# A change to a kernel

A Trainium2 kernel in raw Bass. Each change is traced through the code before it is run; then its result is given, and at the end why.

## The inputs

From the reference program:

~~~python
D_MODEL = 2048
BATCH = 1
SEQ = 256
DEPTH = 2
MIX_WIDTH = D_MODEL
N_MIXERS = 4
GROUP_WIDTH = MIX_WIDTH // N_MIXERS
FN_HEADS = 4
FN_HEAD_DIM = GROUP_WIDTH // FN_HEADS
S5_GROUP_CH = 16
S5_GROUPS = GROUP_WIDTH // S5_GROUP_CH
S5_STATE = 64
HEAD_DIM = 128
ATT_HEADS = GROUP_WIDTH // HEAD_DIM
KV_HEADS = ATT_HEADS // 2
Q_BLOCK = 128
GRID_W = 64
ROPE_THETA = 10000.0
AXIS_ROT_DIM = HEAD_DIM // 2
RW_HEAD_DIM = 64
RW_HEADS = GROUP_WIDTH // RW_HEAD_DIM
RW_DECAY_LORA = 32
RW_AICL_LORA = 32
RW_GATE_LORA = 96
RW_GN_EPS = 64e-5
PEER_HEADS = 8
PEER_KEY_DIM = 128
PEER_HALF = PEER_KEY_DIM // 2
PEER_N_KEYS = 128
PEER_EXPERTS = PEER_N_KEYS * PEER_N_KEYS
PEER_TOPK = 16
PEER_CHUNK = 128
NORM_EPS = 1e-6
COL_SIZES = (GROUP_WIDTH, GROUP_WIDTH, ATT_HEADS * HEAD_DIM, KV_HEADS * HEAD_DIM,
             KV_HEADS * HEAD_DIM, GROUP_WIDTH, GROUP_WIDTH, GROUP_WIDTH, GROUP_WIDTH)
PROJ_WIDTH = sum(COL_SIZES)
kernel_name = 'hymba_style_hybrid_encoder_peer'
~~~

The reference program's inputs, by name, type and shape:

~~~text
x: float32 [1, 256, 2048]
norm_mix: float32 [2, 2048]
w_in: float32 [2, 2048, 4096]
fourier_w: float32 [2, 512, 512]
s5_lam_re: float32 [2, 2, 32, 64]
s5_lam_im: float32 [2, 2, 32, 64]
s5_log_step: float32 [2, 2, 32]
s5_b_re: float32 [2, 2, 32, 64, 16]
s5_b_im: float32 [2, 2, 32, 64, 16]
s5_c_re: float32 [2, 2, 32, 16, 64]
s5_c_im: float32 [2, 2, 32, 16, 64]
s5_d: float32 [2, 32, 16]
s5_w_glu: float32 [2, 512, 512]
attn_q_norm: float32 [2, 128]
attn_k_norm: float32 [2, 128]
rwkv_mu: float32 [2, 4, 2, 512]
rwkv_w0: float32 [2, 2, 512]
rwkv_w1: float32 [2, 2, 512, 32]
rwkv_w2: float32 [2, 2, 32, 512]
rwkv_a0: float32 [2, 2, 512]
rwkv_a1: float32 [2, 2, 512, 32]
rwkv_a2: float32 [2, 2, 32, 512]
rwkv_g1: float32 [2, 512, 96]
rwkv_g2: float32 [2, 96, 512]
rwkv_k_k: float32 [2, 512]
rwkv_k_a: float32 [2, 512]
rwkv_r_k: float32 [2, 8, 64]
rwkv_ln_w: float32 [2, 512]
rwkv_ln_b: float32 [2, 512]
branch_norm: float32 [2, 2048]
w_out: float32 [2, 2048, 2048]
norm_ffn: float32 [2, 2048]
peer_w_query: float32 [2, 2048, 1024]
peer_sub_keys: float32 [2, 8, 2, 128, 64]
peer_u: float32 [2, 16384, 2048]
peer_v: float32 [2, 16384, 2048]
~~~

## The kernel

This version passes the check below. Parts that the changes do not touch are left out, as marked.

~~~python
import math
from contextlib import ExitStack
import numpy as np
import concourse.bass as bass
from concourse import mybir
P = 128
F32 = mybir.dt.float32
U32 = mybir.dt.uint32
ALU = mybir.AluOpType
ACT = mybir.ActivationFunctionType
AX = mybir.AxisListType
DEPTH, SEQ, D = 2, 256, 2048
TB = SEQ // P
KT = D // P
GW = 512
GT = GW // P
# ... lines 17 to 47 left out
for _name, _n in (("norm_mix", 16), ("norm_ffn", 16), ("mu", 32), ("w0", 8), ("a0", 8), ("k_k", 4), ("k_a", 4),
                  ("r_k", 4), ("ln_w", 4), ("ln_b", 4), ("branch", 16), ("s5_d", 4), ("q_norm", 1), ("k_norm", 1)):
# ... lines 50 to 53 left out
def constants(mixing):
    p = np.arange(P)[:, None]
    q = np.arange(P)[None, :]
    parts = {"ident": p == q, "ones": np.ones((P, P)), "heads": p // RH == q // RH}
# ... lines 58 to 67 left out
    sq = np.concatenate([2 * np.pi * (p + b * P) * t[None, :] / SEQ for b in range(TB)], 1).reshape(P, TB, SEQ)
    parts["dft_seq"] = np.concatenate([np.cos(sq), -np.sin(sq)], 2).reshape(P, TB * 2 * SEQ)
# ... lines 70 to 79 left out
    parts["eps"] = np.full((P, 1), NORM_EPS)
# ... lines 81 to 91 left out
    def __call__(self, instruction, sem=None, wait=True):
# ... lines 93 to 97 left out
def build(nc, t, out):
    _, where = constants(False)
    whole = ExitStack()
    with whole:
# ... lines 102 to 106 left out
        def sb(stack, name, shape, dt=F32):
            return stack.enter_context(nc.sbuf_tensor(name, shape, dt))
# ... lines 109 to 115 left out
        def c(name, a=None, b=None):
            lo, hi = where[name]
            return consts[:, lo if a is None else lo + a:hi if b is None else lo + b]
        def col(name, i=0, n=1):
            at = ROWS[name][0] + i
            return pcol[:, at:at + n]
# ... lines 122 to 134 left out
        with nc.Fori(0, DEPTH) as layer:
            rw = ExitStack()
            ycT = sb(rw, "ycT", [P, 16, SEQ])
# ... lines 138 to 141 left out
            mixers(nc, t, layer, sem, sb, ps, c, col, x, pcol, mus, mixT, rwT, ycT)
            mix.close()
            arena = sb(rw, "arena", [P, 9 * 1024])
            bank = ps(rw, "bank", [P, 8, 512])
            out_w = {"place": arena[:, 0:8192].rearrange("p (i k n) -> p i k n", i=2, k=HALF_K),
                     "in": [sem(f"out_w_in{i}") for i in range(2)], "used": sem("out_w_used")}
            rwkv(nc, t, layer, sem, sb, bank, c, col, mus, rwT, ycT, arena, out_w)
# ... lines 149 to 151 left out
            at = lambda name, shape, kb: nc.alloc_sbuf_tensor_at(name, shape, F32, offset=low + kb * KB)
            query = {"w": at("query_w", [P, WRING, KT, P], 56), "skT": at("skT", [P, PEER_H, KEYS], 4),
                     "sk": at("rt_sk", [P, PEER_H, 2, KEYS // 2], 0), "squares": at("rt_squares", [P, GW], 8),
                     "rms": sb(rw, "rms", [P, 3, TB]), "w_in": [sem(f"query_in{i}") for i in range(WRING)]}
            hT = [ycT[:, 4 * g:4 * g + 4] for g in range(4)]
            route(nc, t, layer, sem, sb, bank, c, col, x, ycT, hT, query, out_w)
# ... lines 158 to 176 left out
def mixers(nc, t, layer, sem, sb, ps, c, col, x, pcol, mus, mixT, rwT, ycT):
# ... lines 178 to 189 left out
    with ExitStack() as st:
# ... lines 191 to 211 left out
        y = ycT[:, 4:8, :]
        bank = ps(st, "pj_bank", [P, 8, 512])
# ... lines 214 to 223 left out
        S = arena[:, 0:2048].rearrange("p (h b n) -> p h b n", h=4, b=TB)
# ... lines 225 to 233 left out
        ROW_SRC = [("norm_mix", t["norm_mix"]), ("norm_ffn", t["norm_ffn"]), ("mu", t["rwkv_mu"]), ("w0", t["rwkv_w0"]),
                   ("a0", t["rwkv_a0"]), ("k_k", t["rwkv_k_k"]), ("k_a", t["rwkv_k_a"]), ("r_k", t["rwkv_r_k"]),
                   ("ln_w", t["rwkv_ln_w"]), ("ln_b", t["rwkv_ln_b"]), ("branch", t["branch_norm"]),
                   ("s5_d", t["s5_d"]), ("q_norm", t["attn_q_norm"]), ("k_norm", t["attn_k_norm"])]
        with nc.Block() as block:
# ... lines 239 to 273 left out
            def _(pe):
                mmul, tr = nc.tensor.matmul, nc.tensor.transpose
# ... lines 276 to 289 left out
                def parts(first, count):
                    for part in range(first, min(first + count, PARTS * len(PIECES))):
                        n, r = divmod(part, PARTS)
                        m, kh = divmod(r, 2)
# ... lines 294 to 297 left out
                        for k in range(8 * kh, 8 * kh + 8):
                            mm = mmul(pj_bank[:, n % 2, m * SEQ:m * SEQ + SEQ], piece[:, n % 2, k, m * P:m * P + P],
                                      hT[:, k, :], start=(m == 0 and k == 0), stop=(k == KT - 1), skip_group_check=True)
# ... lines 301 to 318 left out
                def drive(i, half):
# ... lines 320 to 322 left out
                    for j in (2 * half, 2 * half + 1):
                        for part in range(2):
                            mm = mmul(bu[:, j, part * SEQ:part * SEQ + SEQ], BT[32 * j:32 * j + 32, part, d * 4 + ct, :],
                                      mixT[32 * j:32 * j + 32, T_B + ct, :], start=(part == 0), stop=True,
                                      skip_group_check=True)
                    mm.then_inc(bu_mm, 1)
                def read_out(i, half):
# ... lines 330 to 333 left out
                    for j in (2 * half, 2 * half + 1):
                        for part in range(2):
                            mm = mmul(yb[32 * j:32 * j + 32, 0:SEQ], CT[:, part, d * 4 + ct, 32 * j:32 * j + 32],
                                      work[:, part, j * SEQ:j * SEQ + SEQ], start=(d == 0 and part == 0),
                                      stop=(d == 1 and part == 1), skip_group_check=True)
# ... lines 339 to 357 left out
                for g in range(3):
                    o = begin()
                    end(mmul(o, c("ones"), flat(qb)[:, g * 512:g * 512 + 512], start=True, stop=True))
                pe.wait_ge(tables_in, 16)
                for h_ in range(4):
                    o = begin()
                    for b in range(TB):
                        mm = mmul(o[:, b * 256:b * 256 + 256], mixT[:, T_A + h_, b * P:b * P + P], mt("dft_ch"),
                                  start=(b == 0), stop=True, skip_group_check=True)
# ... lines 367 to 369 left out
                for g in range(3):
                    o = begin()
                    end(mmul(o, mt("rot"), flat(qk)[:, g * 512:g * 512 + 512], start=True, stop=True))
# ... lines 373 to 379 left out
                for hp in range(2):
                    o = begin()
                    for e in range(2):
                        for b in range(TB):
                            for part in range(2):
                                at = (b * 2 + part) * SEQ
                                mm = mmul(o[:, e * 256:e * 256 + 256], Z[:, 2 * hp + e, b, part * P:part * P + P],
                                          mt("dft_seq", at, at + SEQ), start=(e == 0 and b == 0 and part == 0),
                                          stop=(b == 1 and part == 1), skip_group_check=True)
                    end(mm)
                pe.wait_ge(rope_ready, 1)
                for h_ in range(4):
                    o = begin()
                    for b in range(TB):
                        mm = mmul(o[:, b * 256:b * 256 + 256], qa[:, h_, b * P:b * P + P], qa[:, 4 + h_ // 2, :],
                                  start=(b == 0), stop=True, skip_group_check=True)
# ... lines 396 to 398 left out
                for mp in range(2):
                    o = begin()
                    for e in range(2):
                        for k in range(GT):
                            m = 2 * mp + e
                            mm = mmul(o[:, e * 256:e * 256 + 256], wf[:, k, m * P:m * P + P], fT[:, k, :],
                                      start=(e == 0 and k == 0), stop=(k == GT - 1), skip_group_check=True)
# ... lines 406 to 417 left out
                for mp in range(2):
                    for e in range(2):
                        m = 2 * mp + e
                        for k in range(GT):
                            mm = mmul(bank[:, 4 + mp, e * 256:e * 256 + 256], wglu[:, k, m * P:m * P + P], y[:, k, :],
                                      start=(e == 0 and k == 0), stop=(k == GT - 1), skip_group_check=True)
                    mm.then_inc(glu_mm, 1)
                pe.wait_ge(unit_out, 23)
                for hp in range(2):
                    o = begin()
                    for e in range(2):
                        h_ = 2 * hp + e
                        for k in range(TB):
                            mm = mmul(o[:, e * 256:e * 256 + 256], vt[:, k, h_ // 2, :], PT_[:, h_, k, :],
                                      start=(e == 0 and k == 0), stop=(k == 1), skip_group_check=True)
# ... lines 433 to 435 left out
            def _(act):
                do = Steps(act, act_own)
                A = nc.scalar
                for b in range(TB):
                    do(A.activation(work[:, 0:2, :].rearrange("p a n -> p (a n)"), x[:, b, :], ACT.Square,
                                    accum_out=ssq[:, b:b + 1]))
                    do(A.activation(ssq[:, 2 + b:3 + b], ssq[:, b:b + 1], ACT.Sqrt, scale=1.0 / D, bias=c("eps")), rms_ready)
# ... lines 443 to 475 left out
                for g in range(3):
                    take(flat(qa)[:, g * 512:g * 512 + 512], ACT.Sqrt, scale=1.0 / HEAD, bias=c("eps"))
# ... lines 478 to 488 left out
                for h_ in range(4):
                    for b in range(TB):
                        i = 2 * h_ + b
                        do(A.activation(Pr[:, h_, b, :], S[:, h_, b, :], ACT.Exp, scale=SCALE,
                                        bias=st8[:, 1, i:i + 1], accum_out=st8[:, 2, i:i + 1]), exps_ready, wait=False)
                for mp in range(2):
                    take(flat(ycT[:, 2 * mp:2 * mp + 2]))
# ... lines 496 to 501 left out
                for hp in range(2):
                    take(flat(ycT[:, 8 + 2 * hp:10 + 2 * hp]))
# ... lines 504 to 548 left out
            def _(dve):
                do = Steps(dve, dve_own)
                V = nc.vector
                for b in range(TB):
                    dve.wait_ge(rms_ready, b + 1)
                    do(V.reciprocal(ssq[:, 4 + b:5 + b], ssq[:, 2 + b:3 + b]))
# ... lines 555 to 564 left out
                for b in range(TB):
                    for q in range(4):
                        dve.wait_ge(hT_mm, 4 * b + q + 1)
                        do(V.tensor_tensor(hT[:, 4 * q:4 * q + 4, b * P:b * P + P],
                                           bank[:, 4 * b + q, :].rearrange("p (k s) -> p k s", k=4),
                                           col("norm_mix", 4 * q, 4).unsqueeze(2).to_broadcast([P, 4, P]), ALU.mult),
# ... lines 571 to 575 left out
                mu = col("mu", 0, 32).rearrange("p (i s g) -> p i s g", i=4, s=2)
# ... lines 577 to 609 left out
                do(V.reciprocal(v[:, 13], v[:, 13]))
# ... lines 611 to 630 left out
                def finish(i):
                    ct = order[i][0]
                    do(V.scalar_tensor_tensor(y[:, ct, :], mixT[:, T_B + ct, :], col("s5_d", ct), yb[:, 0:SEQ],
# ... lines 634 to 670 left out
                do(V.reciprocal(qa, qa))
                for i in range(6):
                    do(V.scalar_tensor_tensor(qk[:, i, :], mixT[:, T_Q + i, :], col("q_norm" if i < 4 else "k_norm"),
# ... lines 674 to 684 left out
                do(V.reciprocal(st8[:, 3], st8[:, 2]))
                p8 = Pr.rearrange("p h b n -> p (h b) n")
                do(V.tensor_tensor(p8, p8, st8[:, 3].unsqueeze(2).to_broadcast([P, 8, SEQ]), ALU.mult), prob_ready)
                for i in range(GT):
                    token_shift(nc, do, col, mus, rwT, ycT[:, 12 + i, :], 3, i)
                dve.wait_ge(glu_out, 2)
                do(V.tensor_tensor(flat(y), flat(y), sig, ALU.mult))
def token_shift(nc, do, col, mus, rwT, dst, kind, i):
    V, src = nc.vector, rwT[:, 4 * kind + i, :]
    do(V.tensor_scalar(dst, src, mus[:, 4 * kind + i:4 * kind + i + 1], None, ALU.mult))
    do(V.scalar_tensor_tensor(dst[:, 1:], src[:, :-1], col("mu", 8 * kind + i), dst[:, 1:], ALU.mult, ALU.add))
    do(V.scalar_tensor_tensor(dst[:, :-1], src[:, 1:], col("mu", 8 * kind + 4 + i), dst[:, :-1], ALU.mult, ALU.add))
OUT_PIECES = [(n, kh) for kh in range(2) for n in range(4)]
# ... lines 698 to 700 left out
def out_piece(nc, t, layer, out_w, engine, i):
    n, kh = OUT_PIECES[i]
    engine.dma_start(out_w["place"][:, i % 2], t["w_out"][layer][kh * HALF_K * P:(kh + 1) * HALF_K * P, n * GW:(n + 1) * GW]
                     .rearrange("(k p) n -> p k n", p=P)).then_inc(out_w["in"][i % 2], 16)
def out_products(nc, out_w, bank, pe, ycT, i, first, last):
    n, kh = OUT_PIECES[i]
    if first == 0:
        pe.wait_ge(out_w["in"][i % 2], 16 * (i // 2 + 1))
    for j in range(first, last):
        b, k = divmod(j, HALF_K)
        mm = nc.tensor.matmul(bank[:, out_bank(n) + b, :], ycT[:, kh * HALF_K + k, b * P:b * P + P], out_w["place"][:, i % 2, k, :],
                              start=(kh == 0 and k == 0), stop=(kh == 1 and k == HALF_K - 1), skip_group_check=True)
    if last == TB * HALF_K:
        mm.then_inc(out_w["used"], 1)
def rwkv(nc, t, layer, sem, sb, bank, c, col, mus, rwT, ycT, arena, out_w):
    both = lambda *names: [f"{n}{d}" for n in names for d in range(2)]
    PE_EV = (["trV"] + both("pa", "pc", "nn") + ["trA"] + both("vp", "sq2") + ["trB", "trK"]
             + both("sq4", "w2", "w4", "sq8", "w8", "x", "no", "z", "qy", "gh"))
    ACT_EV = ["trV", "trA"] + both("vp", "sq2") + ["trB", "trK"] + both("sq4", "sq8", "x", "no", "gh")
    DVE_EV = both("pa", "pc", "nn", "w2", "w4", "w8", "z", "qy", "gh")
# ... lines 721 to 723 left out
    up_mm, up_out, kq_ready, kq_mm, root_out, prepared = [sem("rw_" + n) for n in ("up_mm", "up_out", "kq", "kq_mm",
                                                                                  "kk_root", "prepared")]
    pe_ev, act_ev, dve_ev = sem("rw_pe"), sem("rw_act"), sem("rw_dve")
    state_mm, out_mm, state_ready, y_ready = sem("rw_state_mm"), sem("rw_out_mm"), sem("rw_state"), sem("rw_y_ready")
    norm_sq, norm_mm, norm_root = sem("rw_norm_sq"), sem("rw_norm_mm"), sem("rw_norm_root")
    stat_mm, root_ready, sqd_ready = sem("rw_stat_mm"), sem("rw_root"), sem("rw_sqd")
    dve_own, act_own, sq_d_ready = sem("rw_dve_own"), sem("rw_act_own"), sem("rw_sq_d")
    Q = 2 * GT
    with ExitStack() as st:
        w1 = sb(st, "rw_w1", [P, GT, P])
        g1 = sb(st, "rw_g1", [P, GT, 96])
        w2 = sb(st, "rw_w2", [P, GW])
        g2 = sb(st, "rw_g2", [96, GW])
        low = sb(st, "rw_low", [P, SEQ])
        lowg = sb(st, "rw_lowg", [96, SEQ])
        zs = ycT[:, 12:16, :]
# ... lines 740 to 753 stand in the diff
        R = sb(st, "rw_r", [P, 2, 4, P])
        mats = {n: arena[:, 1024 * i:1024 * i + 1024].rearrange("p (d j k) -> p d j k", d=2, j=4)
                for i, n in enumerate(("NT", "NTo", "Rb", "Aak", "Rk", "N", "N2T", "N2", "W"))}
        mats["N4T"], mats["N4"], mats["N8"] = mats["NT"], mats["N"], mats["N2T"]
        Yo = mats["N2"]
        Bt = sb(st, "rw_bt", [P, 2, TB, P])
        Kt = sb(st, "rw_kt", [P, 2, TB, P])
        Vt = sb(st, "rw_vt", [P, TB, P])
        G = sb(st, "rw_G", [P, NCH, Q, RH])
        QT = sb(st, "rw_QT", [P, Q, SEQ])
        yin = sb(st, "rw_yin", [P, GT, SEQ])
        bonus = sb(st, "rw_bonus", [P, GT, SEQ])
        gt = sb(st, "rw_gt", [P, GT, SEQ])
        S = arena[:, 8192:9216].rearrange("p (d q k) -> p d q k", d=2, q=Q)
        sq_d, rstd_d = spare, kq
# ... lines 769 to 773 left out
        with nc.Block() as block:
# ... lines 775 to 789 left out
                        sp.wait_ge(out_w["used"], i - 1)
                    out_piece(nc, t, layer, out_w, sp, i)
            @block.tensor
            def _(pe):
                mmul, tr = nc.tensor.matmul, nc.tensor.transpose
                pe.wait_ge(w_in, 80)
                for k in range(GT):
                    mmul(bank[:, 0, 0:SEQ], w1[:, k, :], zs[:, k, :], start=(k == 0), stop=(k == GT - 1))
                for k in range(GT):
                    mm = mmul(bank[0:96, 1, 0:SEQ], g1[:, k, :], zs[:, k, :], start=(k == 0), stop=(k == GT - 1))
                mm.then_inc(low_mm, 1)
                def head_sums(i, which):
                    pe.wait_ge(kq_ready, 2 * i + which + 1)
                    mmul(bank[:, 6 + which, 0:SEQ], c("heads"), kq[:], start=True, stop=True).then_inc(kq_mm, 1)
                pe.wait_ge(low_out, 3)
# ... lines 805 to 816 stand in the diff
                    for u in range(4):
# ... lines 818 to 824 stand in the diff
                    AR = ARs[:, i % 2]
                    dve = lambda name: pe.wait_ge(dve_ev, at(DVE_EV, i, name))
                    act = lambda name: pe.wait_ge(act_ev, at(ACT_EV, i, name))
                    ev = lambda mm: mm.then_inc(pe_ev, 1)
                    last = i == GT - 1
                    pe.wait_ge(prepared, i + 1)
                    for b in range(TB):
                        mm = tr(bank[:, 6, b * P:b * P + P], sv[:, b * P:b * P + P], c("ident"))
                    ev(mm)
                    if i:
                        pe.wait_ge(dve_ev, at(DVE_EV, i - 1, "gh1"))
                        pe.wait_ge(act_ev, at(ACT_EV, i - 1, "gh1"))
                    def pairs(d, left, banks):
                        for b in range(TB):
                            for e in range(2):
                                r = slice(RH * e, RH * e + RH)
                                mm = mmul(bank[:, banks[e], b * 256:b * 256 + 256], left[r, d, b * P:b * P + P],
                                          AR[r, d, b, :, :].rearrange("p a s -> p (a s)"), start=(b == 0), stop=True,
                                          skip_group_check=True)
                        ev(mm)
                    def product(d, b, left, right):
                        for j in range(4):
                            mm = mmul(bank[:, b, j * P:j * P + P], left[:, d, j, :], right[:, d, j, :],
                                      start=(j == 0), stop=True, skip_group_check=True)
                        return mm
                    pairs(0, BH, (0, 1))
                    pairs(1, BH, (2, 3))
                    pairs(0, KH, (4, 5))
                    dve("pa0")
                    pairs(1, KH, (0, 1))
                    for d in range(2):
                        dve(("pa1", "pc0")[d])
                        for b in range(TB):
                            for e in range(2):
                                r = slice(RH * e, RH * e + RH)
                                mm = mmul(bank[:, 2 + 2 * d + e, b * P:b * P + P], AR[r, d, b, 0, :], BH[r, d, b * P:b * P + P],
                                          start=(b == 0), stop=True, skip_group_check=True)
# ... lines 862 to 870 left out
                    for d in range(2):
                        for j in range(4):
                            e, b = divmod(j, 2)
                            mm = mmul(bank[:, d, j * RH:j * RH + RH], mats["Aak"][:, d, j, :],
                                      Vt[:, b, e * RH:e * RH + RH], start=(j == 0), stop=True, skip_group_check=True)
                        ev(mm)
                    for d in range(2):
                        dve(f"nn{d}")
                        product(d, 2 + 2 * d, mats["N"], mats["NT"])
                        ev(product(d, 3 + 2 * d, mats["NT"], mats["N"]))
                    turn("trB", 6, lambda d, b: BTc[:, d, b * P:b * P + P])
                    act("trA")
                    turn("trK", 7, lambda d, b: KTc[:, d, b * P:b * P + P])
                    for d in range(2):
                        act(f"sq2{d}")
                        product(d, 2 * d, mats["N2"], mats["N2T"])
# ... lines 887 to 895 stand in the diff
                        ev(product(d, d, mats["N4"], mats["W"]))
                    for d in range(2):
                        ev(product(d, 2 + d, mats["N4T"], mats["N4"]))
                    for d in range(2):
                        act(f"sq8{d}")
                        dve(f"w4{d}")
                        ev(product(d, 4 + d, mats["N8"], mats["W"]))
                    for d in range(2):
                        dve(f"w8{d}")
                        ev(product(d, d, mats["W"], R))
                    for d in range(2):
                        act(f"x{d}")
                        ev(product(d, 2 + d, mats["NTo"], R))
                    for d in range(2):
                        act(f"no{d}")
# ... lines 911 to 913 left out
                    for d in range(2):
                        dve(f"z{d}")
                        for b in range(TB):
                            for e in range(2):
                                j, rows = 2 * e + b, slice(RH * e, RH * e + RH)
                                mmul(bank[rows, d, b * P:b * P + P], R[:, d, j, RH:P], mats["Rb"][:, d, j, :],
                                     start=(b == 0), stop=True, skip_group_check=True)
                                mmul(bank[rows, d, 256 + b * P:384 + b * P], R[:, d, j, 0:RH], mats["Rb"][:, d, j, :],
                                     start=False, stop=False, skip_group_check=True)
                                mm = mmul(bank[rows, d, 256 + b * P:384 + b * P], Vt[:, b, e * RH:e * RH + RH],
                                          mats["Rk"][:, d, j, :], start=False, stop=True, skip_group_check=True)
                        ev(mm)
                    act("trK")
                    for d in range(2):
# ... lines 928 to 930 left out
                        for b in range(TB):
                            for e in range(2):
                                rows = slice(RH * e, RH * e + RH)
                                for step in ("G", "H: U", "H: V"):
                                    for q in range(CPB):
                                        j, k = 2 * e + b, slice(CH * q, CH * q + CH)
                                        o = bank[rows, 2 + q, b * P:b * P + P]
                                        if step == "G":
                                            mmul(o[:, 0:RH], R[k, d, j, RH:P], Bt[k, d, b, rows], start=(b == 0), stop=True,
                                                 skip_group_check=True)
                                        elif step == "H: U":
                                            mmul(o[:, RH:P], Bt[k, d, b, rows], R[k, d, j, 0:RH], start=False, stop=False,
                                                 skip_group_check=True)
                                        else:
                                            mm = mmul(o[:, RH:P], Kt[k, d, b, rows], Vt[k, b, rows], start=False, stop=True,
                                                      skip_group_check=True)
# ... lines 947 to 949 left out
                for n in range(NCH):
                    pe.wait_ge(state_ready, n + 1)
                    if n < NCH - 1:
                        for q in range(Q):
                            for e in range(2):
                                r = slice(RH * e, RH * e + RH)
                                mm = mmul(bank[r, 4 + n % 2, q * RH:q * RH + RH], G[r, n, q, :], S[r, n % 2, q, :],
                                          start=(q == 0), stop=True, skip_group_check=True)
                        mm.then_inc(state_mm, 1)
                    for q in range(Q):
# ... lines 960 to 962 left out
                        for e in range(2):
                            r = slice(RH * e, RH * e + RH)
                            mm = mmul(bank[r, 2 * d + i // 2, at_:at_ + CH], S[r, n % 2, q, :], QT[r, q, ch * CH:ch * CH + CH],
                                      start=(n == 0 and i % 2 == 0), stop=True, skip_group_check=True)
                    mm.then_inc(out_mm, 1)
                wo = lambda i, first, last: out_products(nc, out_w, bank, pe, ycT, i, first, last)
                wo(0, 0, 3)
                pe.wait_ge(y_ready, 1)
                for g in range(2):
                    mm = mmul(bank[:, 4 + g, :], c("heads"), flat(yin[:])[:, g * 512:g * 512 + 512], start=True, stop=True)
# ... lines 973 to 975 left out
                for g in range(2):
                    mm = mmul(bank[:, 4 + g, :], c("heads"), sqd[:, g * 512:g * 512 + 512], start=True, stop=True)
# ... lines 978 to 981 left out
                for k in range(GT):
                    mm = mmul(bank[:, 4, 0:SEQ], c("ones"), sq_d[:, k, :], start=(k == 0), stop=(k == GT - 1))
# ... lines 984 to 987 left out
            def _(act):
# ... lines 989 to 993 left out
                do(A.activation(lowg[:], bank[0:96, 1, 0:SEQ], ACT.Sigmoid), low_out)
                def kk_root(i):
                    act.wait_ge(kq_mm, 2 * i + 1)
                    do(A.activation(kk[:], bank[:, 6, 0:SEQ], ACT.Sqrt, bias=c("eps_kk")), root_out)
                for i in range(GT):
                    act.wait_ge(up_mm, i + 1)
                    for d in range(2):
                        do(A.activation(decay(i)[:, d], bank[:, d, 0:SEQ], ACT.Sigmoid, bias=col("w0", 4 * d + i)), up_out, wait=False)
                        do(A.activation(rate(i)[:, d], bank[:, 2 + d, 0:SEQ].rearrange("p (n k) -> p n k", n=4), ACT.Sigmoid,
                                        bias=col("a0", 4 * d + i)), up_out, wait=False)
                    do(A.copy(gt[:, i, :], bank[:, 4, 0:SEQ]), up_out, wait=False)
                    if i in (0, GT - 1):
                        q2 = QT[:, 0:2] if i == 0 else QT[:, 2:]
                        q2 = q2.rearrange("p q s -> p (q s)")
                        act.wait_ge(up_out, 5 if i == 0 else 21)
# ... lines 1009 to 1019 stand in the diff
                    pe("trV")
                    do(A.copy(flat(Vt[:]), bank[:, 6, 0:256]), act_ev, wait=False)
                    pe("trA")
                    src = bank[:, 7, :].rearrange("p (d b e k) -> p d b e k", d=2, b=TB, e=2)
                    dst = R[:, :, :, RH:P].rearrange("p d (e b) k -> p d b e k", e=2)
                    do(A.copy(dst[:, 0], src[:, 0]), wait=False)
                    do(A.copy(dst[:, 1], src[:, 1]), act_ev, wait=False)
                    for d in range(2):
                        pe(f"vp{d}")
                        do(A.copy(R[:, d, :, 0:RH], bank[:, d, 0:256].rearrange("p (j k) -> p j k", j=4)), act_ev, wait=False)
                    for d in range(2):
                        pe(f"sq2{d}")
                        do(A.copy(jk(mats["N2T"], d), bank[:, 2 + 2 * d, :]), wait=False)
                        do(A.copy(jk(mats["N2"], d), bank[:, 3 + 2 * d, :]), act_ev, wait=False)
                    pe("trB")
                    do(A.copy(Bt[:].rearrange("p d b k -> p (d b k)"), bank[:, 6, :]), act_ev, wait=False)
                    pe("trK")
                    do(A.copy(Kt[:].rearrange("p d b k -> p (d b k)"), bank[:, 7, :]), act_ev, wait=False)
                    for d in range(2):
                        pe(f"sq4{d}")
                        do(A.copy(jk(mats["N4T"], d), bank[:, 2 * d, :]), wait=False)
# ... lines 1041 to 1046 stand in the diff
                            do(A.copy(jk(dst, d), bank[:, b0 + d, :]), act_ev, wait=False)
                    for d in range(2):
                        act.wait_ge(dve_ev, at(DVE_EV, i, f"gh{d}"))
                        dst = H[:, ::-1, 2 * i + d, :] if d else H[:, :, 2 * i + d, :]
                        src = bank[:, 2:6, 0:256].rearrange("p q (b n) -> p b q n", b=TB)[:, :, :, RH:P]
                        do(A.copy(dst.rearrange("p (b q) k -> p b q k", b=TB), src), act_ev, wait=False)
                act.wait_ge(stat_mm, 2)
                do(A.activation(sqd, bank[:, 4:6, :].rearrange("p b n -> p (b n)"), ACT.Sqrt, scale=1.0 / RH,
                                bias=c("eps_gn")), root_ready)
                act.wait_ge(stat_mm, 3)
                do(A.activation(rstd_d[:], bank[:, 4, 0:SEQ], ACT.Sqrt, scale=1.0 / GW, bias=c("eps")), root_ready)
            @block.vector
            def _(dve):
                do = Steps(dve, dve_own)
                V = nc.vector
                shift = lambda dst, kind, i: token_shift(nc, do, col, mus, rwT, dst, kind, i)
                do(V.tensor_scalar(keep[:], col("k_a", 0, 4), -1.0, 1.0, ALU.mult, ALU.add), wait=False)
                do(V.memset(D1[:], 0.0))
                do(V.memset(Pe[:], 1.0))
# ... lines 1066 to 1070 left out
                def prepare_1(i):
                    shift(sr[:], 0, i)
                    shift(sk[:], 1, i)
                    shift(sv[:], 2, i)
                    do(V.scalar_tensor_tensor(kq[:], sk[:], col("k_k", i), sk[:], ALU.mult, ALU.mult))
                    do(V.tensor_scalar(kq[:], kq[:], col("k_k", i), None, ALU.mult), kq_ready)
                def prepare_3(i):
                    if i == 0:
                        dve.wait_ge(up_out, 5)
                    do(V.tensor_scalar(n64(kd[:]), rate(i), col("k_a", i), keep[:, i:i + 1], ALU.mult, ALU.add))
                    do(V.tensor_tensor(kd[:], kd[:], on2(sk[:]), ALU.mult))
                    dve.wait_ge(root_out, i + 1)
                    do(V.tensor_tensor(kq[:], kd[:, 0, :], kd[:, 1, :], ALU.add), wait=False)
                    do(V.reciprocal(kk[:], kk[:]))
                    do(V.scalar_tensor_tensor(kq[:], sr[:], col("r_k", i), kq[:], ALU.mult, ALU.mult), kq_ready, wait=False)
                    do(V.scalar_tensor_tensor(kk[:], sk[:], col("k_k", i), kk[:], ALU.mult, ALU.mult))
                    do(V.tensor_tensor(n64(kb[:]), rate(i), n64(on2(kk[:])), ALU.mult))
                def prepare_2(i):
# ... lines 1089 to 1091 left out
                    for d in range(2):
                        s0 = CH - 1 if d else 0
                        do(V.tensor_copy(D1[:, d, s0::CH], dec[:, d, s0::CH]), wait=(d == 1))
# ... lines 1095 to 1097 left out
                    for d in range(2):
                        o = slice(None, None, -1) if d else slice(None)
                        do(V.tensor_tensor_scan(Pc[:, d, o], dec[:, d, o], D1[:, d, o], 0.0, ALU.mult, ALU.add), wait=(d == 1))
                    do(V.reciprocal(IP[:], Pc[:]), wait=False)
                    do(V.tensor_copy(n32(Pe[:, 0, :])[:, :, 1:], n32(Pc[:, 0, :])[:, :, :-1]), wait=False)
                    do(V.tensor_copy(n32(Pe[:, 1, :])[:, :, :-1], n32(Pc[:, 1, :])[:, :, 1:]), wait=False)
                    do(V.tensor_copy(pend[:, 0, :], Pc[:, 0, CH - 1::CH]), wait=False)
                    do(V.tensor_copy(pend[:, 1, :], Pc[:, 1, 0::CH]))
                def prepare_4(i):
                    AR = ARs[:, i % 2]
                    for d in range(2):
                        do(V.scalar_tensor_tensor(AR[:, d, :, 0, :], s2(Pe[:, d, :]), -1.0, s2(kk[:]), ALU.mult, ALU.mult),
                           wait=False)
                        do(V.tensor_tensor(AR[:, d, :, 1, :], s2(Pc[:, d, :]), s2(sr[:]), ALU.mult), wait=False)
                    do(V.tensor_tensor(KH[:], kd[:], IP[:], ALU.mult), wait=False)
                    do(V.tensor_tensor(BH[:], kb[:], IP[:], ALU.mult), wait=False)
                def prepare_5(i):
                    nn = lambda a: n32(flat(a[:]))
                    do(V.tensor_tensor(nn(wend), nn(IP), flat(pend[:]).unsqueeze(2).to_broadcast([P, 16, CH]), ALU.mult))
                    do(V.tensor_tensor(BTc[:], kb[:], wend[:], ALU.mult), wait=False)
                    do(V.tensor_tensor(KTc[:], kd[:], wend[:], ALU.mult), wait=False)
# ... lines 1119 to 1134 stand in the diff
                    m4 = lambda m: c(m).unsqueeze(1).unsqueeze(1).to_broadcast([P, 2, TB, P])
                    eb = lambda a, d: a[:, d].rearrange("p (e b) k -> p e b k", e=2)
                    def masked(d, b0, half, dst, mask, sem=None, wait=True):
                        src = bank[:, b0:b0 + 2, 256 * 0:512].rearrange("p e (b k) -> p e b k", b=TB)
                        do(V.tensor_tensor(eb(mats[dst], d), src[:, :, :, P * half:P * half + P], m4(mask), ALU.mult), sem,
                           wait=wait)
                    for name, d, b0 in (("pa", 0, 0), ("pa", 1, 2), ("pc", 0, 4), ("pc", 1, 0)):
                        w = "UL"[d]
                        pe(f"{name}{d}")
                        if name == "pa":
                            masked(d, b0, 1, "Rb", "m32" + w + "i", wait=False)
                            masked(d, b0, 0, "NT", "m16" + w, wait=False)
                            masked(d, b0, 0, "NTo", "mX" + w, dve_ev)
                            do(V.tensor_tensor(mats["W"][:, d], mats["NT"][:, d],
                                               c("ident").unsqueeze(1).to_broadcast([P, 4, P]), ALU.add), wait=False)
                        else:
                            masked(d, b0, 0, "Aak", "m32" + w, wait=False)
                            masked(d, b0, 1, "Rk", "m32" + w + "i", dve_ev, wait=False)
                    for d in range(2):
                        pe(f"nn{d}")
                        src = bank[:, 2 + 2 * d:4 + 2 * d, 0:256].rearrange("p e (b k) -> p e b k", b=TB)
                        do(V.tensor_tensor(eb(mats["N"], d), src, m4("m16" + "LU"[d]), ALU.mult), dve_ev, wait=(d == 1))
                    for d in range(2):
                        do(V.tensor_tensor(diag[:, d], c("ident64").unsqueeze(1).to_broadcast([P, NCH, RH]),
                                           pend[:, d, :].unsqueeze(2).to_broadcast([P, NCH, RH]), ALU.mult), wait=(d == 1))
                    def grow(name):
                        for d in range(2):
                            pe(f"{name}{d}")
                            do(V.tensor_tensor(jk(mats["W"], d), bank[:, (0 if name == "w4" else 4) + d, :],
                                               jk(mats["W"], d), ALU.add), dve_ev, wait=False)
                    more = i < GT - 1
# ... lines 1166 to 1181 stand in the diff
                           wait=False)
                        if d == 0:
                            do(V.tensor_copy(yin[:, i, :], bank[:, d, 256:512]), dve_ev)
                        else:
                            do(V.tensor_tensor(yin[:, i, :], bank[:, d, 256:512], yin[:, i, :], ALU.add), dve_ev)
                    if more:
                        prepare_5(i + 1)
                    for d in range(2):
                        pe(f"gh{d}")
                        dst = G[:, ::-1, 2 * i + d, :] if d else G[:, :, 2 * i + d, :]
                        src = bank[:, 2:6, 0:256].rearrange("p q (b n) -> p b q n", b=TB)[:, :, :, 0:RH]
                        do(V.tensor_tensor(dst.rearrange("p (b q) k -> p b q k", b=TB), src,
                                           diag[:, d].rearrange("p (b q) k -> p b q k", b=TB), ALU.add), dve_ev, wait=False)
                do(V.memset(S[:, 0], 0.0), state_ready)
                dve.wait_ge(act_ev, at(ACT_EV, GT - 1, "gh1"))
# ... lines 1197 to 1211 left out
                do(V.reciprocal(sqd, sqd))
                do(V.tensor_tensor(dlt, dlt, sqd, ALU.mult))
                for i in range(GT):
                    y = dlt[:, i * SEQ:i * SEQ + SEQ]
                    do(V.tensor_scalar(y, y, col("ln_w", i), col("ln_b", i), ALU.mult, ALU.add))
                do(V.tensor_tensor(dlt, dlt, flat(bonus[:]), ALU.add))
                do(V.tensor_tensor(flat(ycT[:, 12:16, :]), dlt, flat(gt[:]), ALU.mult))
                do(V.tensor_tensor(sq_d[:], ycT[:, 12:16, :], ycT[:, 12:16, :], ALU.mult), sq_d_ready)
                dve.wait_ge(root_ready, 2)
                do(V.reciprocal(rstd_d[:], rstd_d[:]))
                for k in range(12, KT):
                    do(V.scalar_tensor_tensor(ycT[:, k, :], ycT[:, k, :], col("branch", k), rstd_d[:], ALU.mult, ALU.mult),
# ... lines 1224 to 1227 left out
def query_products(nc, query, bank, hT, h, first, last):
    for k in range(first, last):
        mm = nc.tensor.matmul(bank[:, h % 2, 0:SEQ], query["w"][:, h % WRING, k, :], hT[k // 4][:, k % 4, :], start=(k == 0),
                              stop=(k == KT - 1), skip_group_check=True)
    return mm
def route(nc, t, layer, sem, sb, bank, c, col, x, ycT, hT, query, out_w):
# ... lines 1234 to 1237 left out
    with ExitStack() as st:
        sk, skT, rms, squares = query["sk"], query["skT"], query["rms"], query["squares"]
        ssq = sb(st, "rt_ssq", [P, 2, 4])
        with nc.Block() as block:
            @block.sync
            def _(sp):
                sp.dma_start(sk[:], t["peer_sub_keys"][layer].rearrange("h e k d -> k h e d")).then_inc(small_in, 16)
# ... lines 1245 to 1250 left out
            def _(pe):
# ... lines 1252 to 1259 left out
                for i in range(EARLY, len(OUT_PIECES)):
                    if i == len(OUT_PIECES) - 2:
                        pe.wait_ge(small_in, 16)
                        pe.wait_ge(x_added, 2)
                        for h in range(PEER_H):
                            mm = tr(bank[:, 6 + h // 4, h % 4 * P:h % 4 * P + P], sk[:, h].rearrange("p e d -> p (e d)"),
# ... lines 1266 to 1271 left out
                    out_products(nc, out_w, bank, pe, ycT, i, 0, TB * HALF_K)
# ... lines 1273 to 1280 left out
            def _(act):
                do = Steps(act, act_own)
                A = nc.scalar
                for g in range(4):
# ... lines 1285 to 1288 left out
                    for b in range(TB):
                        act.wait_ge(x_added, 2 * g + b + 1)
                        do(A.activation(squares[:], x[:, b, g * GW:(g + 1) * GW], ACT.Square,
                                        accum_out=ssq[:, b, g:g + 1]), sums_ready)
                act.wait_ge(sum_ready, 1)
                do(A.activation(rms[:, 1], rms[:, 0], ACT.Sqrt, scale=1.0 / D, bias=c("eps")), rms_ready)
            @block.vector
            def _(dve):
                do = Steps(dve, dve_own)
                V = nc.vector
                def turned(g):
                    dve.wait_ge(turn_mm, g + 1)
                    a = 6 if g == 3 else out_bank(g)
                    do(V.tensor_tensor(hT[g].rearrange("p k (b s) -> p b k s", b=TB),
                                       bank[:, a:a + 2, :].rearrange("p b (k s) -> p b k s", k=4),
                                       col("norm_ffn", 4 * g, 4).unsqueeze(1).unsqueeze(3).to_broadcast([P, TB, 4, P]),
                                       ALU.mult), hT_ready)
                for g in range(4):
# ... lines 1307 to 1310 left out
                    for b in range(TB):
                        xs = x[:, b, g * GW:(g + 1) * GW]
# ... lines 1313 to 1318 left out
                do(V.reciprocal(rms[:, 2], rms[:, 1]))
def served(j):
    return BEFORE + max(j - FIRST + 1, 0) * 9 // 10
def experts(nc, t, layer, sem, sb, bank, c, x, hT, query, W, low, layer_base, row_in):
# ... lines 1323 to 1333 left out
    with ExitStack() as st:
        at = lambda name, shape, kb, dt=F32: nc.alloc_sbuf_tensor_at(name, shape, dt, offset=int(low + kb * 1024))
# ... lines 1336 to 1353 left out
        over = lambda name, shape, kb, dt=F32: nc.alloc_sbuf_tensor_at(name, shape, dt, offset=int(scratch + kb * 1024))
# ... lines 1355 to 1368 left out
        with nc.Block() as block:
# ... lines 1370 to 1413 left out
            def _(pe):
                mmul, tr = nc.tensor.matmul, nc.tensor.transpose
                def scores(h):
# ... lines 1417 to 1419 left out
                    for b in range(TB):
                        for e in range(2):
                            r = slice(64 * e, 64 * e + 64)
                            mm = mmul(bank[:, 2 + e, b * P:b * P + P], qT[r, h % 2, b * P:b * P + P],
                                      query["skT"][r, h, :], start=(b == 0), stop=True, skip_group_check=True)
# ... lines 1425 to 1436 left out
                def tile(j):
# ... lines 1438 to 1443 left out
                    for k in range(KT):
                        if j == 0 and k % 4 == 0:
                            pe.wait_ge(h_scaled, k // 4 + 1)
                        mm = mmul(o, ring[:, j % SLOTS, k * P:k * P + P], hT[k // 4][:, k % 4, 0:DENSE], start=(k == 0),
                                  stop=(k == KT - 1))
                    mm.then_inc(tile_mm, 1)
                def gates(g):
# ... lines 1451 to 1453 left out
                    for i in range(GROUP):
                        mm = mmul(bank[:, G_BANKS[g % len(G_BANKS)], i * KEYS:i * KEYS + KEYS], hot2[:, g % 2, i, :],
                                  hot1[:, g % 2, i, :], start=(i == 0), stop=True, skip_group_check=True)
# ... lines 1457 to 1468 left out
                def fold(s, n):
# ... lines 1470 to 1477 left out
                    mmul(bank[r, 6 + n % 2, :], c("fold"), sums[:, n * GW:n * GW + GW], start=True, stop=True)\
# ... lines 1479 to 1499 left out
                for j in range(TILES):
# ... lines 1501 to 1508 left out
                    for m in range(KT):
# ... lines 1510 to 1512 left out
                        mm = mmul(bank[:, at_, lo:lo + DENSE], ring[:, i % SLOTS, m * P:m * P + P], W[:, j, :],
                                  start=(j == 0 and m % 3 == 0), stop=(j == TILES - 1), skip_group_check=True)
# ... lines 1515 to 1531 left out
            def _(act):
                A = nc.scalar
                def scores_out(h):
                    act.wait_ge(score_mm, h + 1)
                    for b in range(TB):
                        A.activation(score[:, b * PEER_H + h], bank[:, 2:4, b * P:b * P + P], ACT.Copy,
                                     scale=query["rms"][:, 2, b:b + 1]).then_inc(score_out, 1)
# ... lines 1539 to 1563 left out
                def widened(s, g):
# ... lines 1565 to 1567 left out
                    A.copy(h_wide[:, g * GW:g * GW + GW], bank[:, 6 + g % 2, :]).then_inc(wide_out, 1)
# ... lines 1569 to 1607 left out
            def _(dve):
# ... lines 1609 to 1639 left out
                def share(b):
# ... lines 1641 to 1643 left out
                    do(V.reciprocal(total[:, b, 1], total[:, b, 0]))
# ... lines 1645 to 1670 left out
                def serve(n):
# ... lines 1672 to 1681 left out
                    if table == 0:
                        V.tensor_tensor_reduce(out=row, in0=row, in1=h_wide[:], scale=1.0, scalar=0.0, op0=ALU.mult,
# ... lines 1684 to 1693 left out
                def fold_add(s, n):
                    dve.wait_ge(fold_mm, 4 * s + n + 1)
                    xs = x[own(s), 1, n * GW:n * GW + GW]
# ... lines 1697 to 1747 left out
                for n in range(2 * 4):
# ... lines 1749 to 1751 left out
                    xs = x[0:count, b, g * GW:g * GW + GW]
# ... lines 1753 to 1773 left out
~~~

## The check

Each version is built for the chip and then run in the instruction-level simulator with its race detector on. The run must end, and the outputs must be finite and agree with the reference within bounds. A version can fail by a data race, a semaphore race, a deadlock, NaN or inf, wrong values, a read of memory that it has not written, or a refusal by the build. The simulator fills memory that was never written with NaN and refuses most reads of bytes that still belong to an earlier tile.

## Change 1, to the kernel above

~~~diff
--- before.py
+++ after.py
@@ -740,14 +740,17 @@
         spare = sb(st, "rw_diag", [P, GT, SEQ])
         H = sb(st, "rw_H", [P, NCH, Q, RH])
         h_flat = H[:].rearrange("p n q k -> p (n q k)")
-        sq = h_flat[:, 0:3072].rearrange("p (k s) -> p k s", k=12)
-        rstd = h_flat[:, 3072:3840].rearrange("p (g s) -> p g s", g=3)
         diag = spare[:].rearrange("p a s -> p (a s)").rearrange("p (d n k) -> p d n k", d=2, n=NCH)
         keep = sb(st, "rw_keep", [P, GT])
-        sr, sk, sv, kk = [sb(st, f"rw_{n}", [P, SEQ]) for n in ("sr", "sk", "sv", "kkn")]
+        shifted = sb(st, "rw_shifted", [P, 3, SEQ])
+        sr, sk, sv = [shifted[:, n, :] for n in range(3)]
+        rstd = shifted
+        kk = sb(st, "rw_kkn", [P, SEQ])
         kq = sb(st, "rw_kq", [P, SEQ])
-        kd, kb, Pc, IP, Pe, D1, BH, KH, wend, BTc = [sb(st, f"rw_{n}", [P, 2, SEQ]) for n in
-                                                     ("kd", "kb", "pc", "ip", "pe", "d1", "bh", "kh", "wend", "btc")]
+        steps = sb(st, "rw_steps", [P, 12, SEQ])
+        kd, kb, Pc, IP, Pe, D1 = [steps[:, 2 * n:2 * n + 2, :] for n in range(6)]
+        sq = steps
+        BH, KH, wend, BTc = [sb(st, f"rw_{n}", [P, 2, SEQ]) for n in ("bh", "kh", "wend", "btc")]
         KTc = sb(st, "rw_ktc", [P, 2, SEQ])
         pend = sb(st, "rw_pend", [P, 2, NCH])
         ARs = sb(st, "rw_ar", [P, 2, 2, TB, 2, P])
@@ -805,12 +808,6 @@
                 pe.wait_ge(up_in, 80)
                 for i in range(GT):
                     if i == 1:
-                        pe.wait_ge(norm_sq, 1)
-                        for g in range(3):
-                            for k in range(4):
-                                mm = mmul(bank[:, 5 + g // 2 * 2, g % 2 * 256:g % 2 * 256 + 256], c("ones"), sq[:, 4 * g + k, :],
-                                          start=(g % 2 == 0 and k == 0), stop=(k == 3), skip_group_check=True)
-                        mm.then_inc(norm_mm, 1)
                         head_sums(0, 0)
                     if i:
                         pe.wait_ge(up_out, 5 * i + (i > 1))
@@ -818,7 +815,6 @@
                         mmul(bank[:, u, 0:SEQ], w2[32 * u:32 * u + 32, i * P:i * P + P], low[32 * u:32 * u + 32, :],
                              start=True, stop=True)
                     mmul(bank[:, 4, 0:SEQ], g2[:, i * P:i * P + P], lowg[:], start=True, stop=True).then_inc(up_mm, 1)
-                pe.wait_ge(norm_root, 2)
                 head_sums(0, 1)
                 pe.wait_ge(up_out, 21)
                 for i in range(GT):
@@ -887,9 +883,16 @@
                         ev(product(d, 2 * d + 1, mats["N2T"], mats["N2"]))
                     for d in range(2):
                         ev(product(d, 4 + d, mats["N2"], mats["W"]))
+                    act("trK")
                     if not last:
-                        act("trK")
                         head_sums(i + 1, 0)
+                    else:
+                        pe.wait_ge(norm_sq, 1)
+                        for g in range(3):
+                            for k in range(4):
+                                mm = mmul(bank[:, 6 + g // 2, g % 2 * 256:g % 2 * 256 + 256], c("ones"), sq[:, 4 * g + k, :],
+                                          start=(g % 2 == 0 and k == 0), stop=(k == 3), skip_group_check=True)
+                        mm.then_inc(norm_mm, 1)
                     for d in range(2):
                         act(f"sq4{d}")
                         dve(f"w2{d}")
@@ -1009,11 +1012,6 @@
                         do(A.activation(q2, q2, ACT.Exp, scale=-math.exp(-0.5)), up_out, wait=False)
                     if i == 0:
                         kk_root(0)
-                        act.wait_ge(norm_mm, 1)
-                        for a, b in ((0, 5), (2, 7)):
-                            n = 2 if a == 0 else 1
-                            do(A.activation(rstd[:, a:a + n].rearrange("p g s -> p (g s)"), bank[:, b, 0:n * SEQ], ACT.Sqrt,
-                                            scale=1.0 / GW, bias=c("eps")), norm_root)
                 for i in range(GT):
                     pe = lambda name: act.wait_ge(pe_ev, at(PE_EV, i, name))
                     jk = lambda a, d: a[:, d].rearrange("p j k -> p (j k)")
@@ -1041,6 +1039,12 @@
                         do(A.copy(jk(mats["N4"], d), bank[:, 2 * d + 1, :]), act_ev, wait=False)
                     if i < GT - 1:
                         kk_root(i + 1)
+                    else:
+                        act.wait_ge(norm_mm, 1)
+                        for a, b in ((0, 6), (2, 7)):
+                            n = 2 if a == 0 else 1
+                            do(A.activation(rstd[:, a:a + n].rearrange("p g s -> p (g s)"), bank[:, b, 0:n * SEQ], ACT.Sqrt,
+                                            scale=1.0 / GW, bias=c("eps")), norm_root, wait=False)
                     for name, dst, b0 in (("sq8", mats["N8"], 2), ("x", R, 0), ("no", Yo, 2)):
                         for d in range(2):
                             pe(f"{name}{d}")
@@ -1119,16 +1123,10 @@
                     dve.wait_ge(kq_mm, 2 * i + 2)
                     do(V.tensor_tensor(bonus[:, i, :], bank[:, 7, 0:SEQ], sv[:], ALU.mult), prepared)
                 prepare_1(0)
-                do(V.tensor_tensor(sq, ycT[:, 0:12, :], ycT[:, 0:12, :], ALU.mult), norm_sq)
                 prepare_3(0)
                 prepare_2(0)
                 prepare_4(0)
                 prepare_5(0)
-                dve.wait_ge(norm_root, 2)
-                do(V.reciprocal(rstd, rstd))
-                for k in range(12):
-                    do(V.scalar_tensor_tensor(ycT[:, k, :], ycT[:, k, :], col("branch", k), rstd[:, k // 4, :],
-                                              ALU.mult, ALU.mult), wait=(k == 11))
                 for i in range(GT):
                     AR = ARs[:, i % 2]
                     pe = lambda name: dve.wait_ge(pe_ev, at(PE_EV, i, name))
@@ -1166,16 +1164,25 @@
                     if more:
                         prepare_1(i + 1)
                         prepare_2(i + 1)
+                    else:
+                        do(V.tensor_tensor(sq[:], ycT[:, 0:12, :], ycT[:, 0:12, :], ALU.mult), norm_sq, wait=False)
                     grow("w2")
                     grow("w4")
                     grow("w8")
                     if more:
                         prepare_3(i + 1)
+                    else:
+                        dve.wait_ge(norm_root, 2)
+                        do(V.reciprocal(rstd[:], rstd[:]), wait=False)
                     for d in range(2):
                         pe(f"z{d}")
                         do(V.tensor_tensor(jk(R, d), bank[:, 4 + d, :], jk(R, d), ALU.add), dve_ev, wait=False)
                     if more:
                         prepare_4(i + 1)
+                    else:
+                        for k in range(12):
+                            do(V.scalar_tensor_tensor(ycT[:, k, :], ycT[:, k, :], col("branch", k), rstd[:, k // 4, :],
+                                                      ALU.mult, ALU.mult), wait=(k == 11))
                     for d in range(2):
                         pe(f"qy{d}")
                         do(V.tensor_tensor(s2(QT[:, 2 * i + d, :]), s2(bank[:, d, 0:SEQ]), AR[:, d, :, 1, :], ALU.add),
~~~

### Trace

**Step 1. The diff by hunks.**
- Hunk 1: `sq` and `rstd` leave `H`. `sr, sk, sv` become slices of `shifted` [P,3,SEQ], which is also `rstd`. `kd, kb, Pc, IP, Pe, D1` become slices of `steps` [P,12,SEQ], which is also `sq`. `BH, KH, wend, BTc` stay separate.
- Hunk 2: PE loses the early norm products (banks 5 and 7) and their `norm_sq` wait.
- Hunk 3: PE loses `pe.wait_ge(norm_root, 2)` before `head_sums(0, 1)`.
- Hunk 4: PE's `act("trK")` becomes unconditional; at i = 3 the norm products go to banks 6 and 7, then `norm_mm`.
- Hunks 5 and 6: ACT's two Sqrt activations move to i = 3 after `sq4`, reading banks 6 and 7, with `wait=False`.
- Hunk 7: DVE loses the early square, reciprocal and 12 scalings.
- Hunk 8: DVE does them at i = 3: square (`wait=False`) before `grow("w2")`, reciprocal (`wait=False`) after `grow("w8")`, scalings after the z adds.

**Step 2. Space and views.** `shifted` holds 3·256 floats, as three tensors did; `steps` holds 12·256, as six tensors of 2·256 did. Nothing grows. The names are now slices of a tensor; `sr[:]`, `Pc[:, d, o]` and `D1[:, d, s0::CH]` index them again. Slicing a slice with a negative or larger step already occurs on `dec[:, d, o]` and `dec[:, d, s0::CH]`, if `dec` is a slice (its definition is left out). `sq[:]` and `rstd[:]` are whole tensors. Shapes agree: `sq` [P,12,256] against `ycT[:, 0:12, :]`.

**Step 3. Does the square destroy live data in `steps`?** At i = 3 the values of head pair 3 were prepared in trip 2. `prepare_4(3)` and `prepare_5(3)` read `kd, kb, Pc, IP, Pe`; the last reader is `KTc` (`wait=False`), followed by the waiting `bonus` multiply. PE reads `BH, KH, BTc, KTc`, all outside `steps`, and `diag` takes `pend`, also outside. `D1` and `Pe` get their memsets afresh at the head of the vector block for the next layer. No live value is lost.

**Step 4. Does `rstd` destroy live `sr, sk, sv`?** PE transposes `sv` for trV of trip 3; ACT waited `pe("trV")` in that trip before writing `rstd`. DVE's reads of `sr` (in `prepare_4`) and `sv` (in `bonus`) precede the square, whose `norm_sq` gates PE, whose `norm_mm` gates ACT. That chain holds.

**Step 5. Banks 6 and 7.** At i = 3 bank 6 held trB and bank 7 held trK. ACT copies trB then trK, and PE now waits `act("trK")` before the norm products, so both reads are finished. Groups: g = 0 starts bank 6, columns 0–255; g = 1 uses columns 256–511 without start, on cleared bits; g = 2 starts bank 7. ACT reads bank 6 with n = 2 (512 columns) and bank 7 with n = 1. These match. The removed `norm_root` wait guarded bank 7, which the early norm no longer uses.

**Step 6. Is there a cycle?** In trip 3 DVE issues the square before `grow("w2")`, so `norm_sq` needs nothing later from PE. PE emits w2 and then waits `norm_sq` = 1. ACT's `sq4` copies come before its `norm_mm` wait, and PE's `act("sq4")` comes after the norm products. ACT then raises `norm_root` to 2 and goes on to sq8. DVE waits w8, then `norm_root` 2, which is already on its way. Each semaphore still gets its old total: 1, 1 and 2. No cycle appears.

**Step 7. What does `wait=False` mean?** The body of `Steps` is left out, but its use shows the sense. The scans carry `wait=(d==1)` and `IP = 1/Pc` follows at once, so the wait stands after the instruction and covers earlier ones. Likewise `NT` is written with `wait=False`, `NTo` waits, and then `W` reads `NT`. In both, DVE's wait on the increment of its just-issued instruction is what makes the DVE result readable by the later DVE instruction.

**Step 8. Square to its readers.** PE reads `sq` after `norm_sq`, raised by the square itself. The later in-place scaling of `ycT` follows the `norm_root` wait, which descends from the square's completion. Closed.

**Step 9. Reciprocal to the scalings.** The new lines are `dve.wait_ge(norm_root, 2)` and `do(V.reciprocal(rstd[:], rstd[:]), wait=False)`. Next come `pe("z0")`, an add into R with `wait=False`, `pe("z1")`, and an add with `wait=False`. Then k = 0 reads `rstd[:, 0, :]`, with `wait=(k == 11)`. Does any wait between imply that the reciprocal finished? The own wait is switched off for all three instructions.

The z waits could help only if PE's z products depended on something DVE raised after the reciprocal. PE reaches z through `act(f"no{d}")`, and its last printed DVE wait before that is `dve(f"w8{d}")`, raised before the reciprocal. ACT's sq8, x and no copies depend on PE alone. Lines 911 to 913 are left out, but DVE raises no event between the reciprocal and z0, and the reciprocal itself raises only the own count, so nothing there could name it. The first later wait that can cover it is after k = 11.

**Step 10. Does the engine's order suffice?** The Trainium skill's VectorE page says the drain does not make a same-engine read-after-write safe without a semaphore. It also reports that one intervening DVE op removed the staleness on chip, and two z adds stand between here. That is a measurement of values, not an ordering by semaphore. The kernel's neighbour shows the needed form: `yin` is written at d = 0 with a wait although a `pe("qy1")` wait and a QT add precede its read. The removed code also kept the wait on `do(V.reciprocal(rstd, rstd))`.

**Step 11. The remaining accesses.** PE's `out_products` read `ycT` after the `state_ready` waits, and the twelfth scaling waits on completion before that. ACT's two `rstd` writes are disjoint and `norm_root` 2 covers both. `H` is now written only by ACT's gh copies among the printed lines.

**Step 12. Weighing.** Aliases, banks and counts close. The one open pair is the `rstd` reciprocal write against the twelve scalings' reads, unordered by any semaphore on every schedule. Values would probably come out right, so the race detector should be what objects. The doubt is whether it counts two intervening instructions on an in-order queue as order. The forecast is a data race on `rstd`.

Verdict before the run: it fails with a data race (chance of passing: 27 in 100).

### Result

The version failed with a data race.

~~~text
RaceCondition: Single-core race (core 0)
READ(rw_shifted) without proper synchronization with prior op WRITE(rw_shifted) which is DVE instruction #624, but this READ is only synchronized with DVE instructions through #623.
Prior Instruction I-4453 : DVE Reciprocal wait:S[rw_norm_root]>=2 out=[dt.float32@rw_shifted_set:[[768, 128], [1, 768]]] in=[dt.float32@rw_shifted_set:[[768, 128], [1, 768]]]  update:S[rw_dve_own]++1
Current Instruction I-4458 : DVE TensorScalarPtr out=[dt.float32@ycT_set:[[4096, 128], [1, 256]]] in=[dt.float32@ycT_set:[[4096, 128], [1, 256]], dt.float32@pcol_set+100:[[122, 128], [1, 1]], dt.float32@rw_shifted_set:[[768, 128], [1, 256]]] op0=AluOpType.mult reverse0=False op1=AluOpType.mult reverse1=False apply_transpose=False is_tensor_scalar_addr=False is_scalar_tensor_tensor=True is_tensor_tensor_scan=False negate_second_output=False  update:S[rw_dve_own]++1
~~~

## Trying a fix

Step 9 found this fault. `I-4453`, DVE #624, is its `rstd` reciprocal over all 768 columns of `rw_shifted`; `I-4458` is the k = 0 scaling reading columns 0–255, synchronized only through #623. The reciprocal needs its own wait back.

~~~diff
--- before.py
+++ after.py
@@ -1174,5 +1174,5 @@
                     else:
                         dve.wait_ge(norm_root, 2)
-                        do(V.reciprocal(rstd[:], rstd[:]), wait=False)
+                        do(V.reciprocal(rstd[:], rstd[:]))
                     for d in range(2):
                         pe(f"z{d}")
~~~

With its own wait restored, the reciprocal completes before the z adds and all twelve scalings. The wait depends only on an instruction already issued, so it adds no cycle; counts and space stay unchanged. The square is ordered to its readers by `norm_sq`, and the two Sqrt writes by `norm_root`. What remains is a second fault hidden behind the first, likely only in left-out uses of the shared tensors. Chance of passing: 88 in 100.

The patched version passed the check.

The run confirms that the restored wait closes the reported pair and that nothing else fails the check; the patched version was not run on a chip. The patch cures the fault. It gives up only the freedom to issue the two z adds, which do not read `rstd`, before the reciprocal has finished. The other printed `wait=False` lines stay as the change left them.

## Why change 1 failed

For two DVE instructions with no explicit drain between them, a read-after-write needs a semaphore wait that covers the producer; order on the queue does not supply it. The Trainium skill's VectorE page says that the DRAIN after each DVE op does not make a same-engine read-after-write safe, and the message shows that the checker applies the rule to this pair although two z adds stand between. Before the change, the default wait on `do(V.reciprocal(rstd, rstd))` protected the scalings.

On a chip, that page measured that one intervening DVE op removes the stale read, and two z adds stand here, so probably only the checker objects. That is a measurement, not a guarantee, and this case was not run on a chip.

The trace in hindsight. Step 9 decided it, by following the z waits back to `dve(f"w8{d}")` and finding no wait that covers the reciprocal. Step 10 rightly separated the measured absence of staleness from an order. The doubt left in step 12, whether two intervening instructions count as order, is settled for the checker: they do not. Step 7 inferred the meaning of `wait=False` because the body of `Steps` is left out; the message and the patched version agree with it. Step 9 named lines 911 to 913 as left out and argued that nothing there could cover the reciprocal; the message bears that out.

To carry over. When a DVE write gains `wait=False`, find the semaphore wait that covers that very instruction before its first DVE reader. A wait on another engine counts only if its chain starts at or after that write.
